# A change to a kernel

A Trainium2 kernel in Tile. Each change is traced through the code before it is run; then its result is given, and at the end why.

## The inputs

From the reference program:

~~~python
D_MODEL = 1024
BATCH = 1
SEQ = 1024
DEPTH = 2
CTX_LEN = 256
GRID_W = 64
N_EVEN = (DEPTH + 1) // 2
N_ODD = DEPTH // 2
A_GROUPS = 4
A_GROUP_DIM = 128
A_WIDTH = A_GROUPS * A_GROUP_DIM
A_CHUNK = 128
B_HEADS = 4
B_HEAD_DIM = 128
B_WIDTH = B_HEADS * B_HEAD_DIM
B_CONV = 3
GDN_CHUNK = 64
AB_SPLITS = (A_WIDTH, 2 * A_WIDTH, 2 * A_WIDTH + 3 * B_WIDTH, 2 * A_WIDTH + 4 * B_WIDTH,
             2 * A_WIDTH + 4 * B_WIDTH + 2 * B_HEADS)
AB_IN = 2 * A_WIDTH + 4 * B_WIDTH + 4 * B_HEADS
AB_MIX = A_WIDTH + B_WIDTH
C_HEADS = 8
C_NOPE = 128
C_ROPE = 64
C_VDIM = 128
C_Q_LORA = 384
C_KV_LORA = 256
C_IN = C_Q_LORA + C_KV_LORA + C_ROPE
Q_BLOCK = 128
ROPE_THETA = 10000.0
D_FF = 2816
FFN_CONV = 3
EPS = 1e-6
kernel_name = 'hybrid_gmlp_gdn_mla_convffn_prefix'
~~~

The reference program's inputs, by name, type and shape:

~~~text
x: float32 [1, 1024, 1024]
c: float32 [1, 1024]
ctx: float32 [1, 256, 1024]
c_ctx: float32 [1024]
ada_w: float32 [2, 1024, 6144]
ada_b: float32 [2, 6144]
norm1_g: float32 [2, 1024]
norm2_g: float32 [2, 1024]
ab_w_in: float32 [1, 1024, 3088]
a_ln_g: float32 [1, 512]
a_ln_b: float32 [1, 512]
a_ws: float32 [1, 4, 128, 128]
a_bs: float32 [1, 4, 128]
b_conv_w: float32 [1, 3, 1536]
b_a_log: float32 [1, 2, 4]
b_dt_bias: float32 [1, 2, 4]
b_norm_g: float32 [1, 128]
ab_w_out: float32 [1, 1024, 1024]
mla_w_in: float32 [1, 1024, 704]
mla_q_norm_g: float32 [1, 384]
mla_kv_norm_g: float32 [1, 256]
mla_w_uq: float32 [1, 384, 1536]
mla_w_ukv: float32 [1, 256, 2048]
mla_w_out: float32 [1, 1024, 1024]
ffn_w_up: float32 [2, 1024, 5632]
ffn_conv_w: float32 [2, 3, 5632]
ffn_w_down: float32 [2, 2816, 1024]
final_g: float32 [1024]
~~~

## The kernel

This version passes the check below. Parts that the changes do not touch are left out, as marked.

~~~python
import math
from contextlib import ExitStack
import concourse.bass as bass
import concourse.tile as tile
from concourse import mybir
F32 = mybir.dt.float32
F32R = mybir.dt.float32r
AF = mybir.ActivationFunctionType
ALU = mybir.AluOpType
AX = mybir.AxisListType
PSUM = bass.MemoryType.PSUM
DRAM = bass.MemoryType.DRAM
P = 128
D = 1024
KD = D // P
SEQ = 1024
CTX = 256
NT = SEQ + CTX
NC = NT // P
DFF = 2816
FT = DFF // P
EPS = 1e-6
NH = 4
CHN = [(0, 256), (256, 512), (768, 512)]
ROUNDS = [[0, 1, 2, 9], [3, 8, 4, 7], [5, 6]]
# ... lines 26 to 28 left out
QLT = 3
KVT = 2
# ... lines 31 to 37 left out
def drain(*gens):
    for g in gens:
        for _ in g:
            pass
def weave(main, fill, n=1, rest=True):
    for _ in main:
        for _ in range(n):
            next(fill, None)
    if rest:
        drain(fill)
def par(*gens):
    alive = True
    while alive:
        alive = False
        for g, n in gens:
            for _ in range(n):
                if next(g, self_end) is not self_end:
                    alive = True
        yield
self_end = object()
def chain(*gens):
    for g in gens:
        for _ in g:
            yield
class Kern:
# ... lines 63 to 84 left out
    def bank(self, name="b"):
        return self.ps.tile([P, 512], F32, tag="b", name=name)
    def cast(self, eng, dst, src):
# ... lines 88 to 92 left out
        else:
            nc.vector.tensor_copy(dst, src)
    def split(self, hi, lo, src, eng):
        self.cast(eng, hi, src)
        self.nc.vector.tensor_tensor(lo, src, f(hi), ALU.subtract)
    def mm3(self, ps, ws, xs, first=True, last=True):
        nc = self.nc
        n = len(ws)
        for i, ((wh, wl), (xh, xl)) in enumerate(zip(ws, xs)):
# ... lines 102 to 104 left out
    def weights(self, pool, src, shape, tag, eng, bufs_raw=2, bufs=2):
        nc = self.nc
        raw = pool.tile(shape, F32, tag=tag + "r", name=tag + "r", bufs=bufs_raw)
        nc.sync.dma_start(raw, src)
        hi = pool.tile(shape, F32R, tag=tag + "h", name=tag + "h", bufs=bufs)
        lo = pool.tile(shape, F32R, tag=tag + "l", name=tag + "l", bufs=bufs)
        self.split(hi, lo, raw, eng)
        return hi, lo
    def temps(self, pool, tag="n", nsq=3, nt=2, nr=2):
        def get(name):
            t = {"m": "sq", "t": "sq"}.get(name, name)
            b = {"sq": nsq, "r": nr, "h": nt}.get(t, 1)
            return pool.tile([P, 512], F32, tag=tag + t, name=tag + name, bufs=b)
        return get
    def rnorm(self, tmp, xs, cn, d, res):
        nc = self.nc
        g = min(4, len(xs))
        ps = self.bank("nsum")
        last = {i % g: i for i in range(len(xs))}
        for i, x in enumerate(xs):
            sq = tmp("sq")[:, :cn]
            if i % 3 == 2:
                nc.gpsimd.tensor_tensor(sq, x, x, ALU.mult)
            else:
                nc.scalar.activation(sq, x, AF.Square)
            q = i % g
            nc.tensor.matmul(ps[32 * q:32 * q + 32, :cn], self.ones[:, :32], sq, start=i < g,
                             stop=i == last[q], tile_position=(0, 32 * q), skip_group_check=True)
        part = tmp("pt")
        nc.vector.tensor_copy(part[:32 * g, :cn], ps[:32 * g, :cn])
        yield
        ps2 = self.bank("nall")
        nc.tensor.matmul(ps2[:, :cn], self.ones[:32 * g, :], part[:32 * g, :cn], start=True, stop=True)
        m, r, t = tmp("m")[:, :cn], tmp("r")[:, :cn], tmp("t")[:, :cn]
        nc.vector.tensor_scalar(m, ps2[:, :cn], 1.0 / (32 * d), EPS, op0=ALU.mult, op1=ALU.add)
        self.rsqrt(r, m, t)
        res.append(r)
    def rsqrt(self, r, m, t):
        nc = self.nc
        self.act(t, m, AF.Ln)
        self.act(r, t, AF.Exp, scale=-0.5)
        nc.scalar.activation(t, r, AF.Square)
        nc.vector.scalar_tensor_tensor(out=t, in0=t, scalar=-0.5, in1=m, op0=ALU.mult, op1=ALU.mult)
        nc.vector.scalar_tensor_tensor(out=r, in0=t, scalar=1.5, in1=r, op0=ALU.add, op1=ALU.mult)
    def affine(self, t, k, gs, sh, hi, lo):
        self.nc.scalar.activation(t, t, AF.Identity, scale=gs[:, k:k + 1], bias=sh[:, k:k + 1])
        self.split(hi, lo, t, "pool")
    def mod_h(self, tmp, xs, cn, gs, sh, h):
        nc = self.nc
        res = []
        yield from self.rnorm(tmp, xs, cn, D, res)
        for k, x in enumerate(xs):
            t = tmp("h")[:, :cn]
            (nc.gpsimd if k % 3 == 2 else nc.vector).tensor_tensor(t, x, res[0], ALU.mult)
            self.affine(t, k, gs, sh, *h(k))
    def ada(self, pool, tag, l, tiles, bufs):
        nc = self.nc
        last, m = None, None
        def finish(u, m):
            ps = self.bank("adat")
            for t in range(4):
                nc.tensor.transpose(ps[:, t * P:(t + 1) * P], m[:, t * P:(t + 1) * P], self.ident)
            md = self.mod[l][:, 4 * u:4 * u + 4, :]
            nc.vector.tensor_reduce(md, ps.rearrange("p (t g r) -> p t r g", t=4, g=4)[:, :, 0:2, :],
                                    axis=AX.X, op=ALU.add)
            nc.vector.tensor_tensor(md, md, bc(self.adab[:, l, 4 * u:4 * u + 4], 2, 2), ALU.add)
        for i in tiles:
# ... lines 172 to 184 left out
            ps = self.bank("ada")[:, :P]
            for k in range(KD):
                q = k % 4
                nc.tensor.matmul(ps[32 * q:32 * q + 32, :], self.cst[:, k, :], w[:, k, :],
                                 start=k < 4, stop=k >= 4, tile_position=(0, 32 * q), skip_group_check=True)
# ... lines 190 to 194 left out
    def gains(self, l, part, g):
        nc = self.nc
        t = self.cp.tile([P, 2, KD], F32, name=f"gs{l}{part}")
        nc.vector.scalar_tensor_tensor(
            out=t, in0=self.mod[l][:, part * KD:(part + 1) * KD, :].rearrange("p k r -> p r k"), scalar=1.0,
            in1=bc(g, 1, 2), op0=ALU.add, op1=ALU.mult)
        return t
    def modv(self, l, part):
        t = self.cp.tile([P, 2, KD], F32, name=f"mv{l}{part}")
        self.nc.vector.tensor_copy(t, self.mod[l][:, part * KD:(part + 1) * KD, :].rearrange("p k r -> p r k"))
        return t
    def ffn(self, l, hv, xv, segs, cs, first, g2, G, fill=None, tail=None):
# ... lines 207 to 210 left out
        with ExitStack() as es:
            wp = es.enter_context(tc.tile_pool(name="ffw", bufs=2))
            self.ffw = wp
            sp = es.enter_context(tc.tile_pool(name="ffs", bufs=1))
            ap = es.enter_context(tc.tile_pool(name="ffa", bufs=2 * G))
            get = self.stream(wp, [w_up[half * FT + ci] for ci in range(FT) for half in range(2)], [P, KD, P],
                              "wu", "pool", 3)
            def down(grp, chunks):
                for c0, cn in chunks:
                    r = cond(c0)
                    for ot in range(KD):
                        ps = self.bank("dn")[:, :cn]
                        self.mm3(ps, [(dh[:, ot * P:(ot + 1) * P], dl[:, ot * P:(ot + 1) * P]) for _, _, dh, dl in grp],
                                 [(a[:, c0:c0 + cn], b[:, c0:c0 + cn]) for a, b, _, _ in grp])
                        dst = xv(ot, c0, cn)
                        nc.vector.scalar_tensor_tensor(out=dst, in0=ps, scalar=g2[:, r, ot:ot + 1], in1=dst,
                                                       op0=ALU.mult, op1=ALU.add)
                        yield
            def up(ci, chunks, pump):
                raws, ys = [], []
                for half in range(2):
                    raws.append(sp.tile([P, n], F32, tag="raw1" if half and ci == 0 else "raw", name="raw"))
                    ys.append(sp.tile([P, n], F32, tag=f"y{half}", name=f"y{half}"))
                def group(half, c0, cn):
                    raw, y = raws[half], ys[half]
                    wh, wl = get(2 * ci + half)
                    ps = self.bank("up")[:, :cn]
                    self.mm3(ps, [(wh[:, k, :], wl[:, k, :]) for k in range(KD)], [hv(k, c0, cn) for k in range(KD)])
                    nc.scalar.activation(raw[:, c0:c0 + cn], ps, AF.Copy)
                    nc.scalar.activation(y[:, c0:c0 + cn], ps, AF.Copy, scale=conv[:, half * FT + ci, 1:2])
                    pump()
                taps = lambda half: self.conv_taps(ys[half], raws[half], conv[:, half * FT + ci, :], segs)
                if ci == 0:
                    get(0)
                    get(1)
                    for c0, cn in chunks:
# ... lines 247 to 251 left out
                else:
                    for half in range(2):
                        for i, (c0, cn) in enumerate(chunks):
                            group(half, c0, cn)
                            if i == 0:
                                get(2 * ci + half + 1)
# ... lines 258 to 262 left out
                self.split(ah, al, ys[1], "pool")
                return ah, al
            def wdown(ci, tag):
                raw = wp.tile([P, D], F32, tag="wur", name="wdr", bufs=3)
                nc.sync.dma_start(raw, w_down[ci])
                b = G if tag == "wd" else 2
                dh = wp.tile([P, D], F32R, tag=tag + "h", name="wdh", bufs=b)
                dl = wp.tile([P, D], F32R, tag=tag + "l", name="wdl", bufs=b)
                self.split(dh, dl, raw, "pool")
# ... lines 272 to 276 left out
            prev, total = iter(()), KD * len(cs)
            for gi, g in enumerate(groups):
                points, count = len(g) * 2 * len(cs) - 2, [-2, 0]
                def pump():
                    count[0] += 1
                    if fill is not None:
                        next(fill, None)
                    while count[0] * total > count[1] * points:
                        count[1] += 1
                        next(prev, None)
                tiles = []
                for ci in g:
                    a = up(ci, first if ci == 0 else cs, pump)
                    if ci == g[-1]:
                        drain(prev)
                    tiles.append((*a, ci))
                last = gi == len(groups) - 1
                tiles = [(ah, al) + wdown(ci, "wu" if last and j >= G else "wd") for j, (ah, al, ci) in enumerate(tiles)]
                if not last:
                    prev = down(tiles, cs)
            if fill is not None:
                drain(fill)
            pend = iter(())
            for c0, cn in cs:
                for i, _ in enumerate(down(tiles, [(c0, cn)])):
                    if i in (3, 6):
                        next(pend, None)
                drain(pend)
                if tail is not None:
                    pend = tail(self.carve(sp, n), c0, cn)
                    next(pend)
            drain(pend)
    def carve(self, sp, n):
        a = sp.tile([P, n], F32, tag="raw", name="ca")
        b = sp.tile([P, n], F32, tag="y0", name="cb")
        c = sp.tile([P, n], F32, tag="y1", name="cc")
        cnt = {"sq": 0, "h": 0}
        h = [slice(0, 512), slice(512, 1024)]
        def get(name):
            if name in cnt:
                cnt[name] += 1
                return a[:, h[cnt[name] % 2]] if name == "sq" else (b, c)[cnt[name] % 2][:, h[1]]
            return {"pt": c[:, h[0]], "m": a[:, h[0]], "t": a[:, h[1]], "r": b[:, h[0]]}[name]
        return get
    def conv_taps(self, y, raw, w, segs):
        nc = self.nc
        for s0, sn, _ in segs:
            e = s0 + sn
            nc.vector.scalar_tensor_tensor(out=y[:, s0 + 1:e], in0=raw[:, s0:e - 1], scalar=w[:, 0:1],
                                           in1=y[:, s0 + 1:e], op0=ALU.mult, op1=ALU.add)
            nc.vector.scalar_tensor_tensor(out=y[:, s0:e - 1], in0=raw[:, s0 + 1:e], scalar=w[:, 2:3],
                                           in1=y[:, s0:e - 1], op0=ALU.mult, op1=ALU.add)
    def proj(self, w, hh, hl, c0, cn):
        ps = self.bank("proj")[:, :cn]
        self.mm3(ps, [(w[0][:, k, :], w[1][:, k, :]) for k in range(KD)],
                 [(hh[:, k, c0:c0 + cn], hl[:, k, c0:c0 + cn]) for k in range(KD)])
        return ps
    def mixer0(self, l0c, gp):
        nc, tc, I, dr = self.nc, self.tc, self.I, self.dr
        hp = tc.alloc_tile_pool(name="h0", bufs=1)
        hh = hp.tile([P, KD, NT], F32R, name="hh")
        hl = hp.tile([P, KD, NT], F32R, name="hl")
        ab = gp.tile([P, NC, 16], F32, name="ab")
        wp = tc.alloc_tile_pool(name="qkvw", bufs=2)
# ... lines 341 to 347 stand in the diff
        ada = self.ada(wp, "wir", 0, range(16, 48), 3)
        with tc.tile_pool(name="qkvs", bufs=2) as sp:
            def side():
                for _ in range(5):
                    yield
                yield from self.alphabeta(sp, hh, hl, ab)
                yield from self.gates(sp, gp, ab)
# ... lines 355 to 365 stand in the diff
        ug = tc.alloc_tile_pool(name="ug", bufs=2)
        invs = [self.gdn_inv(bp, r) for r in range(len(ROUNDS))]
        with tc.tile_pool(name="gpre", bufs=2) as sp:
            def chunks():
                seq = [(r, c) for r, rd in enumerate(ROUNDS) for c in rd]
                load, done = [self.gdn_load(sp, seq[0][1])], None
                yield
                yield
                for i, (r, c) in enumerate(seq):
                    if i + 1 < NC:
                        load.append(self.gdn_load(sp, seq[i + 1][1]))
                    self.gdn_chunk(sp, c, *load.pop(0))
                    if done is not None:
                        next(invs[done])
# ... lines 380 to 391 stand in the diff
        self.wo_get = self.stream(self.wo, [I["w_out0"][0, ot] for ot in range(KD)], [P, 4, P], "wo", "pool")
        self.yp = tc.alloc_tile_pool(name="y0", bufs=1, side="right")
        yh = self.yp.tile([P, 4, NT], F32R, name="yah")
        yl = self.yp.tile([P, 4, NT], F32R, name="yal")
        def ya():
            for c0 in range(0, NT, 256):
                t = self.yp.tile([P, 4, 256], F32, tag="yr", name="yr", bufs=2)
                nc.sync.dma_start(t, dr["ya"][:, :, c0:c0 + 256])
                yield
# ... lines 401 to 407 stand in the diff
        hp.release()
        self.dump("ya", dr["ya"])
        return yh, yl
    def norm0(self, xp, hh, hl, ada):
        nc, I = self.nc, self.I
        tmps = self.temps(xp)
        xs = []
        for c0, cn in CHN:
            x = xp.tile([P, KD, cn], F32, name=f"x0_{c0}")
            nc.sync.dma_start(x, I["x"][:, :, c0:c0 + cn])
            xs.append(x)
        for x, (c0, cn) in zip(xs, CHN):
            res = []
            drain(self.rnorm(tmps, [x[:, k, :] for k in range(KD)], cn, D, res))
            for k in range(KD):
                (nc.gpsimd if k % 3 == 2 else nc.vector).tensor_tensor(x[:, k, :], x[:, k, :], res[0], ALU.mult)
        drain(ada)
        self.consts()
        self.sh1, self.gs1 = self.modv(0, 0), self.gains(0, 1, self.ng[:, 0])
        for x, (c0, cn) in zip(xs, CHN):
            r = 1 if c0 < CTX else 0
            for k in range(KD):
                self.affine(x[:, k, :], k, self.gs1[:, r, :], self.sh1[:, r, :], hh[:, k, c0:c0 + cn],
# ... lines 431 to 437 stand in the diff
                for k in range(KD):
                    q = k % 4
                    nc.tensor.matmul(ps[32 * q:32 * q + 32, :cn], self.wab[:, k, :], f(h[:, k, c0:c0 + cn]),
                                     start=a == 0 and k < 4, stop=a == 1 and k >= 4, tile_position=(0, 32 * q),
                                     skip_group_check=True)
            nc.scalar.copy(abt[:, c0:c0 + cn], ps[:, :cn])
        yield
        ps = self.bank("abt")
        for c in range(NC):
            nc.tensor.matmul(ps[:, c * 16:(c + 1) * 16], abt[:, c * P:(c + 1) * P], self.sel, start=True, stop=True)
        nc.vector.tensor_copy(ab.rearrange("p c r -> p (c r)"), ps[:, :NC * 16])
        yield
    def products(self, get, i, hh, hl, evac):
        for n, (c0, cn) in enumerate(CHN):
            ps = self.proj(get(i), hh, hl, c0, cn)
            if n == 0:
                get(i + 1)
            evac(ps, c0, cn)
            yield
    def conv_evac(self, ct, raw, y):
        return lambda ps, c0, cn: self.nc.scalar.copy(raw[:, c0:c0 + cn], ps)
    def conv_centre(self, ct, raw, y):
        self.nc.gpsimd.tensor_scalar(y, raw, self.bconv[:, ct, 1:2], 0.0, op0=ALU.mult, op1=ALU.add)
        self.conv_taps(y, raw, self.bconv[:, ct, :], [(0, CTX, 1), (CTX, SEQ, 0)])
    def qk(self, get, i0, sp, hh, hl, kq):
        typ = 1 if i0 == 0 else 0
        y = [kq[:, 1 - typ, hd].rearrange("p c i -> p (c i)") for hd in range(NH)]
        ct = [NH * typ + hd for hd in range(NH)]
        room = lambda: sp.tile([P, NT], F32, tag="raw", name="raw")
        def finish(hd, raw):
            self.conv_centre(ct[hd], raw, y[hd])
            self.act(y[hd], y[hd], AF.Silu)
        if i0 == 0:
            get(0)
            get(1)
            raws = [room(), room()]
            for c0, cn in CHN:
                for hd in range(2):
                    self.conv_evac(ct[hd], raws[hd], y[hd])(self.proj(get(hd), hh, hl, c0, cn), c0, cn)
                    yield
            get(2)
            for hd in range(2):
                finish(hd, raws[hd])
        for hd in range(2 if i0 == 0 else 0, NH):
            raw = room()
            yield from self.products(get, i0 + hd, hh, hl, self.conv_evac(ct[hd], raw, y[hd]))
            finish(hd, raw)
    def vtiles(self, get, i0, sp, hh, hl):
        tok = iter(())
# ... lines 487 to 562 stand in the diff
        z = room("z", [P, NC, 8])
        nz = room("nz", [P, NC, 8])
        nc.vector.tensor_tensor(z, ab[:, :, 0:8], bc(self.gpar[:, 1, :], 1, NC), ALU.add)
        nc.vector.tensor_scalar(nz, z, -1.0, None, op0=ALU.mult)
        nc.vector.tensor_tensor(nz, z, nz, ALU.min)
        self.act(nz, nz, AF.Exp)
        self.act(nz, nz, AF.Ln, bias=1.0)
        nc.vector.tensor_scalar(z, z, 0.0, None, op0=ALU.max)
        nc.vector.tensor_tensor(z, z, nz, ALU.add)
        ea = room("ea", [P, 8])
        self.act(ea, self.gpar[:, 0, :], AF.Exp)
        la = room("la", [P, NC, 8])
        nc.vector.scalar_tensor_tensor(out=la, in0=z, scalar=-1.0, in1=bc(ea, 1, NC), op0=ALU.mult, op1=ALU.mult)
        self.beta = gp.tile([P, NC, 8], F32, name="beta")
        nc.vector.tensor_scalar(nz, ab[:, :, 8:16], -1.0, 80.0, op0=ALU.mult, op1=ALU.min)
        self.act(nz, nz, AF.Exp)
        nc.vector.tensor_scalar(nz, nz, 1.0, None, op0=ALU.add)
        nc.vector.reciprocal(self.beta, nz)
        self.gc = gp.tile([P, NC, 8], F32, name="gc")
        self.egc = gp.tile([P, NC, 8], F32, name="egc")
        self.ekd = gp.tile([P, NC, 8], F32, name="ekd")
        self.ge = gp.tile([P, NC, 8], F32, name="ge")
        n = NC * 4
        laf = room("laf", [P, 2, NC, 4])
# ... lines 587 to 589 left out
        ps = self.bank("cum")
# ... lines 591 to 593 left out
        for d in range(2):
            nc.tensor.matmul(ps[:, (2 + d) * n:(3 + d) * n], self.ones, laf[:, d].rearrange("p c h -> p (c h)"),
                             start=True, stop=True)
        for d in range(2):
            hs = slice(4 * d, 4 * d + 4)
# ... lines 599 to 607 left out
        ps = self.bank("gct")
        nc.tensor.transpose(ps[:NC * 8, :P], self.gc.rearrange("p c h -> p (c h)"), self.ident)
        gr = room("gr", [NC * 8, P])
        nc.vector.tensor_copy(gr, ps[:NC * 8, :P])
        nc.sync.dma_start(self.gcd, gr)
    def gdn_load(self, sp, c):
# ... lines 614 to 616 left out
        kq = sp.tile([P, 2, NH, P], F32, tag="kqc", name="kqc")
        nc.sync.dma_start(kq, self.dr["t4"][c, :, 0:2])
        return rb, kq
    def gdn_chunk(self, sp, c, rb, kq):
        nc, dr = self.nc, self.dr
        pss = []
        for h2 in range(2):
            ps = self.bank("gs")
            for j in range(2):
                h = 2 * h2 + j
                nc.tensor.matmul(ps[:, j * 256:(j + 1) * 256], kq[:, 0, h, :], kq[:, :, h, :], start=True, stop=True)
            pss.append(ps.rearrange("p (h a i) -> p h a i", h=2, a=2))
# ... lines 629 to 634 left out
        nc.gpsimd.tensor_tensor(dec[:, 4:], dec[:, 4:], bc(self.mask[1], 1, 4), ALU.add)
        self.act(dec, dec, AF.Exp)
        for d in range(2):
            for h2 in range(2):
                i0 = 4 * d + 2 * h2
                nc.vector.tensor_tensor(na[:, d, 1, 2 * h2:2 * h2 + 2, :], pss[h2][:, :, 1, :], dec[:, i0:i0 + 2, :],
# ... lines 641 to 646 left out
        nc.sync.dma_start(dr["na"][c], na)
    def gdn_inv(self, bp, r):
        nc, dr = self.nc, self.dr
        chunks = ROUNDS[r]
        nb4 = 4 * len(chunks)
        half = NH * nb4
        npart = 2 * half
        nb = bp.tile([P, 32, 32], F32, name=f"nb{r}")
        for d in range(2):
            for i, c in enumerate(chunks):
                for n in range(NH):
                    p0 = d * half + n * nb4 + 4 * i
                    src = dr["na"][c, :, d, 0, n]
                    src = bass.AP(tensor=src.tensor, offset=src.offset, ap=[[32 * src.ap[0][0] + 32, 4], [src.ap[0][0], 32], [1, 32]])
                    nc.sync.dma_start(nb[p0:p0 + 4], src)
# ... lines 662 to 667 left out
        self.cast("pool", nt[half:npart], nb[half:npart].rearrange("p m c -> p c m"))
        yield
        for j in range(31):
            ni, ncol = 31 - j, j + 1
            t = tmp[:npart, :ni * ncol].rearrange("p (i c) -> p i c", i=ni)
            nc.vector.tensor_tensor(t, bc(nt[:npart, j, j + 1:], 2, ncol), bc(x[:npart, j, :ncol], 1, ni), ALU.mult)
            nc.vector.tensor_tensor(x[:npart, j + 1:, :ncol], x[:npart, j + 1:, :ncol], t, ALU.subtract)
            if j % 4 == 3:
                yield
        self.cast("pool", nb[:npart], x[:npart].rearrange("p m c -> p c m"))
        for d in range(2):
            for name, src in (("dinv", (x, nb)[d]), ("einv", (nb, x)[d])):
                for n in range(NH):
                    p0 = d * half + n * nb4
                    nc.sync.dma_start(dr[name][r, d, :nb4, :, n, :], src[p0:p0 + nb4])
        yield
    @staticmethod
    def block(t, c, d):
        for r, rd in enumerate(ROUNDS):
            if c in rd:
                i = 4 * rd.index(c)
                return t[r, d, i:i + 4].rearrange("b m n c -> (b m) n c")
# ... lines 690 to 701 stand in the diff
            def evac(ps, c0, cn):
                u = sp.tile([P, 512], F32, tag="u", name="u")[:, :cn]
                nc.scalar.copy(u, ps)
                nc.sync.dma_start(self.dr["u"][:, ct, c0:c0 + cn], u)
            yield from self.products(get, i0 + ct, hh, hl, evac)
    def spatial(self, sp, hh, hl, wv, wl):
        nc, I, dr = self.nc, self.I, self.dr
        ps = self.bank("lnb")
        for g in range(4):
            nc.tensor.matmul(ps[:, g * P:(g + 1) * P], self.lnb[:, g * P:(g + 1) * P], self.wst[:, g, :],
                             start=True, stop=True)
        bias = self.bsb
        nc.vector.tensor_tensor(bias, ps.rearrange("p (g i) -> p g i", g=4), bias, ALU.add)
        def tail(c, v):
            st = sp.tile([P, 6], F32, tag="st", name="st")
            mv = sp.tile([P, 2], F32, tag="mv", name="mv")
            rs = sp.tile([P, 1], F32, tag="rs", name="rs")
            nc.vector.bn_stats(st, v)
            nc.vector.bn_aggr(mv, st)
            nc.vector.tensor_scalar(rs, mv[:, 1:2], EPS, None, op0=ALU.add)
            nc.gpsimd.tensor_tensor(rs, rs, self.mhalf, ALU.pow)
            nc.vector.tensor_scalar(v, v, mv[:, 0:1], rs, op0=ALU.subtract, op1=ALU.mult)
        def mix(c, v, u):
            ps = self.bank("mix")
# ... lines 726 to 729 left out
            for g in range(4):
                nc.vector.scalar_tensor_tensor(out=s[:, g, :], in0=ps[:, g * P:(g + 1) * P], scalar=self.lng[:, g:g + 1],
                                               in1=bias[:, g, :], op0=ALU.mult, op1=ALU.add)
            nc.gpsimd.tensor_tensor(u, s, u, ALU.mult)
            nc.sync.dma_start(dr["ya"][:, :, c * P:(c + 1) * P], u)
        prev = None
        for c in range(NC):
            t0 = c * P
            u = sp.tile([P, 4, P], F32, tag="uu", name="uu")
            nc.sync.dma_start(u, dr["u"][:, :, t0:t0 + P])
            ps = self.bank("av")
            self.mm3(ps, [(hh[:, k, t0:t0 + P], hl[:, k, t0:t0 + P]) for k in range(KD)],
                     [(wv[:, k, :], wl[:, k, :]) for k in range(KD)])
# ... lines 743 to 752 left out
    def gdn_scan(self, o):
        nc, tc, dr = self.nc, self.tc, self.dr
# ... lines 755 to 757 left out
        for i in range(2):
# ... lines 759 to 762 left out
            Es.append(e)
            D1s.append(d1)
        chunk = lambda d, s: s if d == 0 else ((1 - s) if s < 2 else 11 - s)
        hsl = [slice(0, 4), slice(4, 8)]
        T = {}
        def loads(s):
            t = T[s] = dict(E=Es[s % 2], D1=D1s[s % 2], cs=[chunk(0, s), chunk(1, s)])
            for name, shape in (("nm", [P, 2, 4, P]), ("at", [P, 2, 4, P]), ("t4", [P, 2, 3, 4, P]), ("rb", [P, 8, P]),
                                ("ei", [P, 8, 32]), ("d2", [P, 2, 4, 32])):
                t[name] = lp.tile(shape, F32, tag=name, name=name)
            for d in range(2):
                c = t["cs"][d]
                nc.sync.dma_start(t["ei"][:, hsl[d]], self.block(dr["einv"], c, d))
                nc.sync.dma_start(t["d2"][:, d], self.block(dr["dinv"], c, d))
                nc.sync.dma_start(t["nm"][:, d], dr["na"][c, :, d, 0])
                nc.sync.dma_start(t["t4"][:, d], dr["t4"][c, :, 1:4])
                nc.sync.dma_start(t["rb"][:, hsl[d], :], self.gcd[c * 8 + 4 * d:c * 8 + 4 * d + 4, :].partition_broadcast(P))
                nc.sync.dma_start(t["at"][:, d], dr["na"][c, :, d, 1])
# ... lines 781 to 784 left out
        sp = tc.alloc_tile_pool(name="scan", bufs=2)
        def prep(s):
            t = T[s]
            cs, t4 = t["cs"], t["t4"]
            for name, b in (("ke", 1), ("kd", 2), ("qg", 2), ("wt", 1)):
                t[name] = sp.tile([P, 8, P], F32, tag=name, name=name, bufs=b)
            for d in range(2):
                for b in range(4):
                    bs = slice(32 * b, 32 * b + 32)
# ... lines 794 to 798 left out
            next(mg)
            self.act(t["rb"], t["rb"], AF.Exp)
            for name, sc in (("ke", self.egc), ("kd", self.ekd)):
                for i in range(8):
                    nc.gpsimd.tensor_scalar(t[name][:, i, :], t4[:, i // 4, 1, i % 4, :], sc[:, cs[i // 4], i:i + 1], 0.0,
                                            op0=ALU.mult, op1=ALU.add)
            yield
            for d in range(2):
                next(mg)
                nc.vector.tensor_tensor(t["qg"][:, hsl[d], :], t["rb"][:, hsl[d], :], t4[:, d, 0], ALU.mult)
                yield
            drain(mg)
            yield
            for d in range(2):
                ps = self.bank("wt")
# ... lines 814 to 818 left out
        drain(prep(0))
        S, outs = None, iter(())
        for s in range(NC):
            t = T.pop(s)
            cs, E, t4 = t["cs"], t["E"], t["t4"]
            nxt = prep(s + 1) if s + 1 < NC else iter(())
            vn = sp.tile([P, 8, P], F32, tag="vn", name="vn", bufs=1)
            Sn = sp.tile([P, 8, P], F32, tag="S", name="S")
            for d in range(2):
                ps = self.bank("vn")
                for h in range(4):
                    i = 4 * d + h
                    nc.tensor.matmul(ps[:, h * P:(h + 1) * P], E[:, i, :], t4[:, d, 2, h, :], start=True, stop=s == 0)
# ... lines 832 to 835 left out
                if d == 0:
                    drain(outs)
                next(nxt, None)
            for d in range(2):
                ps = self.bank("su")
                for h in range(4):
                    i = 4 * d + h
                    hs = slice(h * P, (h + 1) * P)
# ... lines 844 to 846 left out
                elif s + 1 < NC:
                    for h in range(4):
                        i = 4 * d + h
                        nc.vector.scalar_tensor_tensor(out=Sn[:, i, :], in0=S[:, i, :],
                                                       scalar=self.ge[:, cs[d], i:i + 1], in1=ps[:, h * P:(h + 1) * P],
                                                       op0=ALU.mult, op1=ALU.add)
                if d == 0:
                    next(nxt, None)
            if s + 2 == NC:
                yield
            next(nxt, None)
            done = []
            for d in range(2):
                c = cs[d]
                ps = self.bank("oo")
# ... lines 862 to 867 left out
                if any(chunk(1 - d, q) == c for q in range(s)):
                    nc.vector.tensor_tensor(o[:, :, c, :], pv, o[:, :, c, :], ALU.add)
                    done.append(c)
                else:
                    nc.scalar.activation(o[:, :, c, :], pv, AF.Copy)
                next(nxt, None)
            if s + 2 < NC:
                loads(s + 2)
            outs = self.gdn_out(sp, o, done)
            next(outs, None)
            S = Sn
        yield
        drain(outs)
# ... lines 881 to 883 left out
    def merge(self, sp, t):
        nc = self.nc
        E, D1, d2, nm = t["E"], t["D1"], t["d2"], t["nm"]
        mm = lambda ps, l, r: nc.tensor.matmul(ps, l, r, start=True, stop=True, skip_group_check=True)
        sl = lambda b, n=32: slice(n * b, n * b + n)
        v = lambda ap: ap.rearrange("p (a b) -> p a b", a=4)
        p0 = sp.tile([P, 2, 4, 32], F32, tag="p0", name="p0", bufs=1)
        pairs = [(0, True, 0, 1), (1, True, 3, 2), (0, False, 2, 3), (1, False, 1, 0)]
        for d, full, a, b in pairs:
            ps = self.bank("pa")
# ... lines 894 to 898 left out
            eng(p0[B, 1 - full], v(ps[B, :P]))
        yield
        for d, full, a, b in pairs:
            ps = self.bank("pa")
            A, B, hs = sl(a), sl(b), slice(4 * d, 4 * d + 4)
            for h in range(4):
                pp, ee = p0[B, 1 - full, h, :], E[B, 4 * d + h, B]
# ... lines 906 to 913 left out
        for d in range(2):
            A, B = sl(d, 64), sl(1 - d, 64)
            ps = self.bank("pa")
# ... lines 917 to 921 left out
        for d in range(2):
            A, B, hs = sl(d, 64), sl(1 - d, 64), slice(4 * d, 4 * d + 4)
            ps = self.bank("pa")
# ... lines 925 to 930 left out
    def gdn_out(self, sp, o, chunks):
        nc = self.nc
        v = lambda t: t.rearrange("p (h i) -> p h i", h=4)
        sqs = []
        for c in chunks:
            sq = sp.tile([P, 512], F32, tag="osq", name="osq")
            sg = sp.tile([P, 4, P], F32, tag="osg", name="osg")
            nc.sync.dma_start(sg, self.dr["sg"][:, :, c * P:(c + 1) * P])
            nc.gpsimd.tensor_tensor(v(sq), o[:, :, c, :], o[:, :, c, :], ALU.mult)
            sqs.append((c, sq, sg))
        yield
        for c, sq, sg in sqs:
            r = sp.tile([P, 512], F32, tag="osr", name="osr", bufs=1)
            m = sp.tile([P, 512], F32, tag="osm", name="osm", bufs=1)
            ps = self.bank("on")
            nc.tensor.matmul(ps, self.ones, sq, start=True, stop=True)
            nc.vector.tensor_scalar(m, ps, 1.0 / P, EPS, op0=ALU.mult, op1=ALU.add)
# ... lines 948 to 950 left out
    def out0(self, get, ys, xa, g1):
        nc = self.nc
        for ot in range(KD):
            w = get(ot)
            for n, (c0, yh, yl) in enumerate(ys):
# ... lines 956 to 962 left out
                dst = xa[:, ot, c0:c0 + cn]
# ... lines 964 to 966 left out
    def mla_in(self, hh, hl, ckh, ckl, krh, krl, cqh, cql):
        nc, tc, I = self.nc, self.tc, self.I
        with ExitStack() as es:
            rp = es.enter_context(tc.tile_pool(name="r1", bufs=1))
            wp = es.enter_context(tc.tile_pool(name="w1", bufs=2))
# ... lines 972 to 976 left out
            pend = iter(())
            get(0)
            get(1)
            for c0, cn in CHN:
                for t in range(KVT):
                    nc.scalar.copy(ckr[:, t, c0:c0 + cn], self.proj(get(t), hh, hl, c0, cn))
                drain(pend)
                pend = self.sub_norm(tmps, [ckr[:, t, c0:c0 + cn] for t in range(KVT)], cn, 256, self.kvg,
                                     lambda t, c0=c0, cn=cn: (ckh[:, t, c0:c0 + cn], ckl[:, t, c0:c0 + cn]))
                next(pend)
            for t in range(QLT):
                for i, (c0, cn) in enumerate(LAT):
# ... lines 989 to 991 left out
                    drain(pend)
                    if t == QLT - 1:
                        pend = self.sub_norm(tmps, [cqr[:, k, c0:c0 + cn] for k in range(QLT)], cn, 384, self.qg_,
                                             lambda k, c0=c0, cn=cn: (cqh[:, k, c0:c0 + cn], cql[:, k, c0:c0 + cn]))
                        next(pend)
            for c0, cn in CHN:
                ps = self.proj(get(5), hh, hl, c0, cn)
                drain(pend)
                src = ps
                if c0 >= CTX:
                    src = sp.tile([P, 512], F32, tag="kr", name="kr")
# ... lines 1003 to 1022 left out
    def queries(self, cqh, cql):
        nc, tc, I, dr = self.nc, self.tc, self.I, self.dr
        with ExitStack() as es:
            wp = es.enter_context(tc.tile_pool(name="wuq", bufs=2))
            sp = es.enter_context(tc.tile_pool(name="suq", bufs=2))
            order = (0, 8, 1, 2, 9, 3, 4, 10, 5, 6, 11, 7)
            get = self.stream(wp, [I["w_uq"][t] for t in order], [P, QLT, P], "wq", "pool")
            for i, t in enumerate(order):
                wh, wl = get(i)
                for c0, cn in LAT:
# ... lines 1033 to 1039 left out
                    src = ps
                    if t >= 8:
                        src = sp.tile([P, 512], F32, tag="qr", name="qr", bufs=1)
# ... lines 1043 to 1054 left out
    def attention(self, ckh, ckl, krh, krl, o, fq, release):
        nc, tc, I, dr = self.nc, self.tc, self.I, self.dr
        NK = NT // P
        NQ = SEQ // P
        wp = tc.alloc_tile_pool(name="wat", bufs=1, side="right")
        kp = tc.alloc_tile_pool(name="kat", bufs=2, side="right")
        hd = {}
# ... lines 1062 to 1077 left out
                vs = [[kp.tile([P, NK, P], F32R, tag=f"v{a}", name=f"v{a}", bufs=3) for a in "hl"] for _ in range(2)]
# ... lines 1079 to 1098 left out
        sp = tc.alloc_tile_pool(name="sat", bufs=2, side="right")
# ... lines 1100 to 1141 left out
        for h in range(AH):
# ... lines 1143 to 1159 left out
            drain(nxt)
# ... lines 1161 to 1165 left out
    def out1(self, o, xa, g1, hA, gs2, sh2):
        nc, tc, I = self.nc, self.tc, self.I
        with ExitStack() as es:
            yp = es.enter_context(tc.tile_pool(name="y1", bufs=1))
            wp = es.enter_context(tc.tile_pool(name="wo1", bufs=2))
            np_ = es.enter_context(tc.tile_pool(name="n2", bufs=1))
# ... lines 1172 to 1175 left out
            pend = iter(())
# ... lines 1177 to 1180 left out
            for c0, cn in LAT:
                for ot in range(KD):
                    dst = xa[:, ot, c0:c0 + cn]
# ... lines 1184 to 1190 left out
                if c0 == 0:
                    pend = self.mod_h(self.temps(np_, nsq=2, nr=1, nt=1), [xa[:, k, :cn] for k in range(KD)], cn,
                                      gs2[:, 0, :], sh2[:, 0, :], lambda k: (hA[0][:, k, :], hA[1][:, k, :]))
            drain(pend)
    def run(self):
        nc, tc, I = self.nc, self.tc, self.I
        with ExitStack() as es:
            self.ps = es.enter_context(tc.tile_pool(name="ps", bufs=8, space=PSUM))
# ... lines 1199 to 1205 left out
            cc = const("cc", [P, KD, 2])
# ... lines 1207 to 1217 left out
            dr = self.dr = dict(t4=dt("t4", [NC, P, 4, NH, P]), na=dt("na", [NC, P, 2, 2, 4, P]),
# ... lines 1219 to 1279 left out
            with ExitStack() as es2:
                yp = es2.enter_context(tc.tile_pool(name="y0a", bufs=1, side="right"))
                wp = es2.enter_context(tc.tile_pool(name="wo0a", bufs=2, side="right"))
# ... lines 1283 to 1286 left out
                drain(self.out0(get, [y], xa, g1))
                drain(scan)
            self.dump("yb", yb)
            CHB = [(0, 256), (512, 512), (256, 256), (1024, 256)]
            hp = tc.alloc_tile_pool(name="h", bufs=1, side="right")
            hh = hp.tile([P, KD, NT], F32R, name="hh1")
            hl = hp.tile([P, KD, NT], F32R, name="hl1")
# ... lines 1294 to 1299 left out
            with ExitStack() as es2:
                yp = es2.enter_context(tc.tile_pool(name="y0b", bufs=1))
                wp = es2.enter_context(tc.tile_pool(name="wo0b", bufs=2))
                np_ = es2.enter_context(tc.tile_pool(name="n0b", bufs=1))
# ... lines 1304 to 1307 left out
                drain(norm(tmps, 256, 256, gs2, sh2), norm(tmps, 1024, 256, gs2, sh2))
# ... lines 1309 to 1350 left out
            hp = tc.alloc_tile_pool(name="hB", bufs=1, side="right")
            hB = [hp.tile([P, KD, 512], F32R, name=f"hB{i}") for i in range(2)]
            with tc.tile_pool(name="n3", bufs=1) as np_:
                drain(self.mod_h(self.temps(np_), [xa[:, k, 512:] for k in range(KD)], 512, gs2[:, 0, :], sh2[:, 0, :],
# ... lines 1355 to 1373 left out
def _layout(np, i):
# ... lines 1375 to 1420 left out
    inv = np.float32(10000.0) ** (-np.arange(16, dtype=np.float32) / np.float32(16))
# ... lines 1422 to 1437 left out
~~~

## The check

Each version is built for the chip and then run in the instruction-level simulator with its race detector on. The run must end, and the outputs must be finite and agree with the reference within bounds. A version can fail by a data race, a semaphore race, a deadlock, NaN or inf, wrong values, a read of memory that it has not written, or a refusal by the build. The simulator fills memory that was never written with NaN and refuses most reads of bytes that still belong to an earlier tile. Tile gives a tile its slot at its first write; tiles of one tag take their slots in the order in which the code first writes them, while other ready work may be reordered; a deadlock over slots is found when the kernel is built.

## Change 1, to the kernel above

~~~diff
--- before.py
+++ after.py
@@ -341,7 +341,7 @@
         with tc.tile_pool(name="x0", bufs=1, side="right") as xp:
             self.norm0(xp, hh, hl, self.ada(wp, "", 0, range(16), 0))
         self.dump("h", hh.bitcast(F32))
-        order = [4, 5, 6, 7, 0, 1, 2, 3, 8, 9, 10, 11, 16, 17, 18, 19, 12, 13, 14, 15]
+        order = [4, 5, 6, 7, 0, 1, 2, 3, 8, 9, 10, 11, 12, 16, 17, 18, 19, 13, 14, 15]
         get = self.stream(wp, [I["w_t"][ct] for ct in order], [P, KD, P], "wi", "pool", 3)
         kqp = tc.alloc_tile_pool(name="kq", bufs=1, side="right")
         kq = kqp.tile([P, 2, NH, NC, P], F32, name="kq")
@@ -355,11 +355,10 @@
                 for _ in range(3):
                     yield
                 yield from self.l2norm(sp, kq, 1)
-                yield from self.l2norm(sp, kq, 0)
             sd = side()
             weave(self.qk(get, 0, sp, hh, hl, kq), par((ada, 2), (sd, 1)), 1, False)
-            weave(self.qk(get, 4, sp, hh, hl, kq), par((ada, 2), (sd, 1)), 1, False)
-            weave(self.vtiles(get, 8, sp, hh, hl), par((ada, 2), (sd, 2)))
+            weave(self.qk(get, 4, sp, hh, hl, kq), par((ada, 2), (sd, 2)), 1, False)
+            weave(self.vtiles(get, 8, sp, hh, hl), par((ada, 2), (chain(sd, self.l2norm(sp, kq, 0)), 2)))
         self.dump("ab", ab)
         kqp.release()
         bp = tc.alloc_tile_pool(name="ginv", bufs=1)
@@ -380,12 +379,13 @@
                     done = r if c == ROUNDS[r][-1] else None
                     yield
                 next(invs[done])
-            weave(self.proj_u(get, 12, ug, hh, hl), chunks())
+            weave(self.proj_u(get, 13, ug, hh, hl), chunks())
+            wvs = self.spatial_weights(wp)
         self.dump("t4", dr["t4"])
         inv = chain(*invs)
         with tc.tile_pool(name="gmv", bufs=2) as sp:
             wv = [sp.tile([P, KD, 512], F32R, name=f"wv{a}", bufs=1) for a in "hl"]
-            weave(self.gate(get, 16, range(2), ug, hh, hl), chain(self.spatial_weights(wp, wv), inv), 1, False)
+            weave(self.gate(get, 17, range(1, 2), ug, hh, hl), chain(wvs(wv), inv), 1, False)
             weave(self.spatial(sp, hh, hl, *wv), inv, 1, False)
         l0c.release()
         self.wo = tc.alloc_tile_pool(name="wo0", bufs=2, side="right")
@@ -401,7 +401,7 @@
                 self.split_y(yh[:, :, c0:c0 + 256], yl[:, :, c0:c0 + 256], t)
         self.wo_get(0)
         self.wo_get(1)
-        weave(self.gate(get, 16, range(2, 4), ug, hh, hl), par((inv, 2), (ya(), 1)))
+        weave(self.gate(get, 18, range(2, 4), ug, hh, hl), par((inv, 2), (ya(), 1)))
         ug.release()
         bp.release()
         wp.release()
@@ -431,7 +431,7 @@
                             hl[:, k, c0:c0 + cn])
     def alphabeta(self, sp, hh, hl, ab):
         nc = self.nc
-        abt = sp.tile([P, NT], F32, tag="sq", name="abt", bufs=1)
+        abt = sp.tile([P, NT], F32, tag="sq", name="abt")
         for c0, cn in CHN:
             ps = self.bank("ab")
             for a, h in enumerate((hh, hl)):
@@ -487,76 +487,89 @@
         for hd in range(NH):
             ct = 2 * NH + hd
             raw, y = [sp.tile([P, NT], F32, tag=t, name=t) for t in ("raw", "y")]
-            for i, _ in enumerate(self.products(get, i0 + hd, hh, hl, self.conv_evac(ct, raw, y))):
-                if i:
-                    next(tok, None)
+            for _ in self.products(get, i0 + hd, hh, hl, self.conv_evac(ct, raw, y)):
+                next(tok, None)
                 yield
             drain(tok)
             self.conv_centre(ct, raw, y)
             self.act(y, y, AF.Silu)
             tok = self.to_tok(sp, y.rearrange("p (c i) -> p c i", c=NC), self.dr["t4"][:, :, 3], hd)
+        for _ in self.gate(get, i0 + NH, range(1), sp, hh, hl, "raw"):
+            next(tok, None)
+            yield
         drain(tok)
-    def gate(self, get, i0, cts, sp, hh, hl):
+    def gate(self, get, i0, cts, sp, hh, hl, tag="u"):
         nc = self.nc
         for ct in cts:
             def evac(ps, c0, cn):
-                g = sp.tile([P, 512], F32, tag="u", name="gate")[:, :cn]
+                g = sp.tile([P, NT if tag == "raw" else 512], F32, tag=tag, name="gate")[:, :cn]
                 self.act(g, ps, AF.Silu)
                 nc.gpsimd.tensor_scalar(g, g, self.bng[:, 0:1], 0.0, op0=ALU.mult, op1=ALU.add)
                 nc.sync.dma_start(self.dr["sg"][:, ct, c0:c0 + cn], g)
-            yield from self.products(get, i0 + ct, hh, hl, evac)
+            yield from self.products(get, i0 + ct - cts[0], hh, hl, evac)
     def l2norm(self, sp, kq, typ):
         nc, dr = self.nc, self.dr
-        def length(hd):
-            src = kq[:, 1 - typ, hd].rearrange("p c i -> p (c i)")
-            sq = sp.tile([P, NT], F32, tag="sq", name="sq", bufs=1)
-            nc.scalar.activation(sq, src, AF.Square)
+        flat = lambda hd, c0, cc: kq[:, 1 - typ, hd, c0:c0 + cc, :].rearrange("p c i -> p (c i)")
+        m, r, t = [sp.tile([P, NC, NH], F32, tag=f"l2{a}", name="l2" + a, bufs=1) for a in "mrt"]
+        for ci, cc in ((0, 4), (4, 4), (8, 2)):
+            n = cc * P
+            sqs = []
+            for h2 in range(2):
+                sq = sp.tile([P, NT], F32, tag="sq", name="sq")
+                for j in range(2):
+                    sqs.append(sq[:, j * 512:j * 512 + n])
+                    nc.scalar.activation(sqs[-1], flat(2 * h2 + j, ci, cc), AF.Square)
             yield
-            ps = self.bank("l2")[:, :NC]
-            for c in range(NC):
-                nc.tensor.matmul(ps[:, c:c + 1], sq[:, c * P:(c + 1) * P], self.ones[:, :1], start=True, stop=True)
-            m, r, t = [sp.tile([P, NC], F32, tag="l2" + a, name="l2" + a) for a in "mrt"]
-            sc = float(P) if typ == 0 else 1.0
-            nc.vector.tensor_scalar(m, ps, sc, EPS * sc, op0=ALU.mult, op1=ALU.add)
-            self.rsqrt(r, m, t)
+            ps = self.bank("l2")
+            for hd in range(NH):
+                nc.tensor.matmul(ps[32 * hd:32 * hd + 32, :n], self.ones[:, :32], sqs[hd], start=True, stop=True,
+                                 tile_position=(0, 32 * hd), skip_group_check=True)
+            part = sp.tile([P, 4, P], F32, tag="tok", name="l2p")
+            nc.vector.tensor_copy(part[:, :cc, :].rearrange("p c i -> p (c i)"), ps[:, :n])
             yield
-            pend = None
-            for ci, cc in ((0, 4), (4, 4), (8, 2), (None, 0)):
+            ps = self.bank("l2t")
+            for c in range(cc):
+                nc.tensor.transpose(ps[:, c * P:(c + 1) * P], part[:, c, :], self.ident)
+            nc.vector.tensor_copy(m[:, ci:ci + cc, :], ps[:, :n].rearrange("p (c h r) -> p c h r", h=NH, r=32)[:, :, :, 0])
+        sc = float(P) if typ == 0 else 1.0
+        nc.vector.tensor_scalar(m, m, sc, EPS * sc, op0=ALU.mult, op1=ALU.add)
+        self.rsqrt(r, m, t)
+        yield
+        pend, tok = None, iter(())
+        for hd in range(NH + 1):
+            for ci, cc in ((0, 4), (4, 4), (8, 2)):
                 if pend is not None:
-                    p0, pc, dg = pend
+                    h0, p0, pc, dg = pend
                     ps = self.bank("l2r")[:, :pc * P]
                     nc.tensor.matmul(ps, self.ones, dg[:, :pc * P], start=True, stop=True)
-                    x = kq[:, 1 - typ, hd, p0:p0 + pc, :].rearrange("p c i -> p (c i)")
+                    x = flat(h0, p0, pc)
                     nc.vector.tensor_tensor(x, x, ps, ALU.mult)
-                if cc:
+                    next(tok, None)
+                    if p0 == 8:
+                        nc.sync.dma_start(dr["t4"][:, :, 1 - typ, h0, :].rearrange("c p i -> p c i"), kq[:, 1 - typ, h0])
+                        if typ == 1:
+                            drain(tok)
+                            tok = self.to_tok(sp, kq[:, 0, h0], dr["t4"][:, :, 2], h0)
+                            next(tok)
+                    pend = None
+                if hd < NH:
                     dg = sp.tile([P, 4 * P], F32, tag="dg", name="dg")
                     for c in range(cc):
-                        nc.gpsimd.tensor_scalar(dg[:, c * P:(c + 1) * P], self.ident, r[:, ci + c:ci + c + 1], 0.0,
+                        nc.gpsimd.tensor_scalar(dg[:, c * P:(c + 1) * P], self.ident, r[:, ci + c, hd:hd + 1], 0.0,
                                                 op0=ALU.mult, op1=ALU.add)
-                    pend = (ci, cc, dg)
-                    yield
-            nc.sync.dma_start(dr["t4"][:, :, 1 - typ, hd, :].rearrange("c p i -> p c i"), kq[:, 1 - typ, hd])
-            if typ == 1:
+                    pend = (hd, ci, cc, dg)
                 yield
-                yield from self.to_tok(sp, kq[:, 0, hd], dr["t4"][:, :, 2], hd)
-        gs = [length(hd) for hd in range(NH)]
-        n = 6 if typ == 0 else 10
-        lag = 3
-        for i in range(n + lag * (NH - 1)):
-            for hd in range(NH):
-                if 0 <= i - lag * hd:
-                    next(gs[hd], None)
+        drain(tok)
+    def to_tok(self, pool, src, dst, hd):
+        nc = self.nc
+        for ci, cc in ((0, 4), (4, 4), (8, 2)):
             yield
-    def to_tok(self, pool, src, dst, hd):
-        nc = self.nc
-        for ci, cc in ((0, 4), (4, 4), (8, 2)):
             ps = self.bank("tt")
             for c in range(cc):
                 nc.tensor.transpose(ps[:, c * P:(c + 1) * P], src[:, ci + c, :], self.ident)
             t = pool.tile([P, 4, P], F32, tag="tok", name="tok")[:, :cc, :]
             nc.scalar.copy(t.rearrange("p c i -> p (c i)"), ps[:, :cc * P])
             nc.sync.dma_start(dst[ci:ci + cc, :, hd, :].rearrange("c p d -> p c d"), t)
-            yield
     def gates(self, sp, gp, ab):
         nc, tc, I = self.nc, self.tc, self.I
         room = lambda name, shape: sp.tile(shape, F32, name=name, tag=name, bufs=1)
@@ -690,12 +703,20 @@
     def split_y(self, yh, yl, src):
         for k in range(4):
             self.split(yh[:, k, :], yl[:, k, :], src[:, k, :], "act")
-    def spatial_weights(self, wp, wv):
-        for t in range(4):
+    def spatial_weights(self, wp):
+        def load(t):
             raw = wp.tile([P, KD, P], F32, tag="wir", name="wvr", bufs=3)
             self.nc.sync.dma_start(raw, self.I["w_t"][20 + t])
-            self.split(wv[0][:, :, t * P:(t + 1) * P], wv[1][:, :, t * P:(t + 1) * P], raw, "act")
-            yield
+            return raw
+        raws = [load(0), load(1)]
+        def halves(wv):
+            for t in range(4):
+                ts = slice(t * P, (t + 1) * P)
+                self.split(wv[0][:, :, ts], wv[1][:, :, ts], raws[t], "act")
+                if t < 2:
+                    raws.append(load(t + 2))
+                yield
+        return halves
     def proj_u(self, get, i0, sp, hh, hl):
         nc = self.nc
         for ct in range(4):
~~~

### Trace

1. The hunks, in order.
- `order`: tile 12 moves from position 16 to position 12; tiles 16..19 now stand at positions 13..16.
- `side()` loses `l2norm(sp, kq, 0)`, which is chained behind `sd` in the `vtiles` weave; `sd` takes 2 steps per yield during `qk(get, 4)`.
- `proj_u` starts at 13; `spatial_weights(wp)` is called right after it.
- `gate` calls become `(17, range(1, 2))` and `(18, range(2, 4))`.
- `abt`: tag "sq" goes from `bufs=1` to the pool's 2.
- `vtiles` pumps `tok` on every yield and ends with gate tile 0 on tag "raw".
- `l2norm` is rewritten: tags sq, tok, dg, l2m/l2r/l2t; banks l2, l2t, l2r.
- `to_tok` yields before each group, not after.
- `spatial_weights` loads two raws early on tag "wir" (3 slots).

2. Weight indices. `gate` uses `i0 + ct - cts[0]`. In `vtiles`, i0 = 8 + 4 = 12, ct 0, so `order[12]` = 12. `proj_u` reads 13..16, tiles 16..19 as before. ct 1 reads position 17, tile 13. ct 2 and 3 read positions 18 and 19, tiles 14 and 15. The old mapping was ct to tile 12+ct, so all four `sg` rows get the same tiles. The last prefetch is `get(20)`, as in the old call with 16+3+1. The body of `stream` is left out.

3. Does `l2norm(kq, 1)` read k before `finish` has written it? Count the `sd` steps. `qk(get, 0)` yields 6 + 3 + 3 = 12 times, at one `sd` step each. `side` spends 5 yields, then `alphabeta`, with at least the 2 printed yields, then `gates`, then 3 yields. Lines between the hunks and parts of `gates` are left out, so the exact count cannot be formed. That first weave and the prefix of `side` are untouched. The old `l2norm` read head 0 on its first step, head 3 nine steps later. The new one squares all four heads on its first step, so that step must be 13 or later. The printed yields give 10. Unprinted yields in `alphabeta` (its loop head) and `gates` decide the remainder: if step 12 or earlier entered `l2norm`, head 3 would be squared before `finish(3)` is traced. That would be a read of unwritten `kq`. This stays open.

4. `l2norm(kq, 0)` now starts only inside the `vtiles` weave, after `qk(get, 4)` has run `finish` for all heads of `kq[:, 1]`. The final weave has `rest=True`, so `drain(fill)` runs `par` until `chain` is exhausted, before `kqp.release()`. The change itself shows attention to trace order for q.

5. Squares, group (0,4), n = 512. Two "sq" tiles are taken, each holding two heads at columns 0..511 and 512..1023 of 1280. Group (8,2): n = 256, columns 0..255 and 512..767. Both slots are live until the four matmuls one step later. `abt` is dead by then, since `alphabeta` finishes earlier in the same generator. The two `l2norm` calls run in sequence through `chain(sd, ...)`, so no third "sq" tile is live.

6. Column-tiled sum. `ps[32*hd:32*hd+32, :n]` takes `ones[:, :32]`, K = 128, with `start=True` each. The Trainium skill, PSUM — Partial Sum Buffer, says that a first matmul clears bits only on the quadrants it writes and that column tiles may share a bank. Each head owns one quadrant and nothing accumulates. `part[:, :cc, :]` receives `ps[:, :n]`, all 128 partitions written.

7. Transpose. `part[:, c, :]` is [(h r), token], so `ps[:, c*P:(c+1)*P]` is [token, (h r)]. The view `p (c h r)` with h = 4, r = 32 at r = 0 gives shape [P, cc, 4], matching `m[:, ci:ci+cc, :]`. Chunks 0..3, 4..7 and 8..9 cover all of `m` before `tensor_scalar(m, m, sc, EPS*sc)`. The copy reads only columns below n, all written by the cc transposes. `r[:, chunk, hd]` is the per-token factor, as the old `r[:, c]` was for each head.

8. Scaling loop. Trip (0,0): `pend` is None, dg is built for chunks 0..3. Trip (0,4): the pending dg scales `flat(0, 0, 4)`. Trip (1,0): the pending (0,8,2) is scaled, p0 == 8, and `kq[:, 1-typ, 0]` is stored complete. Trip (4,0) finishes head 3, `pend = None`, and two empty trips follow. At most one older "dg" is live when a new one is written, within 2 slots. `r[:, ci+c, hd:hd+1]` is a [P,1] SBUF scalar, legal on GpSimd.

9. `to_tok` for k. `next(tok)` stops at the leading yield. The three following scaling trips each emit one group, and the third exhausts the generator. Head 3 is emitted by the final `drain(tok)`. It is created after the last scale of head h0, so the transposes read normalised k.

10. Tag "tok", 2 slots, is shared by `part` and both `to_tok` streams. A `to_tok` tile is written and stored within one step. `part` stays live across one yield. In that gap `vtiles` may write one tok tile per yield, or up to three in `drain(tok)`; these rotate on the other slot if any free slot is handed out. Slots come from a free pool, so `part` holding one leaves one that frees after each DMA. In the `vtiles` weave with 2 steps per yield, the gap may span one main step. A cycle would need the vtiles tile to wait for `part`, whose readers are PE transposes placed later. The other slot's holder is released by its own DMA, which depends on nothing later, so no cycle forms.

11. Tag "raw" in `gate`: g is [P, NT], and each use is written then stored within `evac`. Head 3's `raw` is dead after `conv_centre`, traced before the gate. `tok` there reads `y`, tag "y". The size equals the existing "raw" tiles.

12. Tag "wir", 3 slots. `raws` hold two slots from the end of `proj_u`. `get(17)` was prefetched inside `proj_u` ct 3, and `weights` splits at once, freeing its raw. In `gate`, `get(18)` at n == 0 takes the third slot, split immediately. Fill step 1 splits raw 0 and loads raw 2, step 2 splits raw 1 and loads raw 3, step 3 splits raw 2.

13. The fourth split. `gate(17, range(1, 2))` yields only 3 times, one per entry of CHN. The weave has `n=1, rest=False`, so `chain(wvs(wv), inv)` gets exactly three `next` calls: t = 0, 1, 2. The old call had `range(2)`, six yields, enough for all four. Is the chain resumed? The next line is `weave(self.spatial(sp, hh, hl, *wv), inv, 1, False)`, with `inv` and not the chain. The chain object is dropped, so t = 3 never runs and `wv[0][:, :, 384:512]` and `wv[1][:, :, 384:512]` are never written.

14. The read. `spatial`, c = 0, runs `mm3(ps, ..., [(wv[:, k, :], wl[:, k, :]) ...])` over all 512 columns. Columns 384..511 lie in pool "gmv", opened after "gpre" closed, so they most likely hold earlier tiles' bytes. The matmul reads bytes that this tile never wrote. Raw 3 is also loaded and never read; its release depends on its DMA alone, so it blocks no slot.

15. Weighing. Step 3 is open and would fail in the same class. Space grows by one "sq" slot of 5 KiB, and the total cannot be formed. The certain fault is step 13: the first `av` matmul reads unwritten columns of `wv` on every schedule. The region is reused pool space, and a refused read is the likely first failure.

Verdict before the run: it reads memory that it has not written, or goes out of bounds (chance of passing: 2 in 100).

### Result

The version read memory that it had not written, or went out of bounds.

~~~text
RuntimeError: Attempt to read data for sbuf tensor wvh_3608 (id: 345) accessed memory that's potentially conflicting with
  - rb_3402 (line 628, 
~~~

## Trying a fix

Step 13 of the trace found this fault. The `wvh_3608` (id 345) refused is `wv[0]`, whose last quarter is never split; `rb_3402`, line 628, is likely the `rb` of `gdn_load` in the closed pool "gpre". The message is cut after that line number.

~~~diff
--- before.py
+++ after.py
@@ -386,5 +386,5 @@
         with tc.tile_pool(name="gmv", bufs=2) as sp:
             wv = [sp.tile([P, KD, 512], F32R, name=f"wv{a}", bufs=1) for a in "hl"]
-            weave(self.gate(get, 17, range(1, 2), ug, hh, hl), chain(wvs(wv), inv), 1, False)
+            weave(self.gate(get, 17, range(1, 2), ug, hh, hl), wvs(wv))
             weave(self.spatial(sp, hh, hl, *wv), inv, 1, False)
         l0c.release()
~~~

The three yields of `gate` split quarters 0 to 2, and `weave` then drains `wvs(wv)`, so quarter 3 is written in both `wv` tiles before `spatial` is traced. No tile is added. `inv` is still pumped in `spatial` and drained beside the last `gate`, before `bp.release()`. Step 3's open count is the remaining risk, but a `kq` fault there would likely have shown before this message; wrong values could still be hidden. Chance of passing: 87 in 100.

The patched version passed the check.

The two runs bear out that all four `halves` steps must be traced before the first `av` matmul of `spatial` reads `wv`; nothing was run on a chip. The patch cures the fault: both `wv` tiles are now fully written. It gives up no `inv` advance that the failing version made beside this `gate`, although the kernel before the change made two there. The try's link of `rb_3402` to `gdn_load` rested on a left-out line.

## Why change 1 failed

The rule comes from the code: `weave` with `n=1` and `rest=False` advances its fill once per yield of the main generator and never drains it, so a fill that is not resumed later loses what remains. Before the change, `range(2)` gave 6 yields, which covered the four splits.

By the code, a chip would be harmed too: the matmul would take stale SBUF bytes as 128 of the 512 weight columns (not run).

The trace in hindsight. Step 13 decided it, with the real cause; step 14 found the read.

Step 3 is false in "Unprinted yields in `alphabeta` (its loop head)": that head is printed and holds no yield, so `alphabeta` yields exactly 2 times and only `gates` has left-out lines. Step 10 is false in "up to three in `drain(tok)`": three pumps pass the leading yield and two groups, so each drain in `vtiles` that has work emits one. Step 15 is false in "Space grows by one "sq" slot": the three `l2` tags grow too, from two [P, NC] slots each to one [P, NC, NH].

The patched version keeps the lines doubted in steps 3 and 15, and its pass settles the early read of head 3 and the space total for the check. Steps 2 and 12 rested on the left-out `stream`, and step 10 guessed at slot choice.

To carry over. When a change shortens the main generator of a `weave` with `rest=False`, lengthens its fill or lowers `n`, count the main generator's yields times `n` against the advances that each fill generator needs, and check whether a later call resumes that same generator before its output is read.
